# A change to a kernel

A Trainium2 kernel in Tile. Each change is traced through the code before it is run; then its result is given, and at the end why.

## The inputs

From the reference program:

~~~python
D_MODEL = 2048
BATCH = 1
SEQ = 256
DEPTH = 2
C_A = 512
H_B = 16
HEAD_DIM = 64
C_B = H_B * HEAD_DIM
C_C = 512
POOL_WINDOWS = (2, 4, 8, 16)
N_POOL_GROUPS = len(POOL_WINDOWS)
C_G = C_C // N_POOL_GROUPS
MIX_WIDTH = C_A + C_B + C_C
IN_WIDTH = 2 * C_A + 3 * C_B + C_C
CONV_WIDTH = 31
CONV_HALF = CONV_WIDTH // 2
DILATED_PATTERNS = ((128, 1), (512, 4), (2048, 16))
ATTN_BLOCK = 64
ROT_DIM = HEAD_DIM // 4
ROPE_THETA = 500000.0
FFN_HIDDEN = int(math.ceil((8 * D_MODEL / 3) / 256) * 256)
EPS = 1e-6
NEG = -1e30
kernel_name = "hybrid_conv_dilatedattn_pool_encoder"
_drawn_inputs = setup_inputs
def setup_inputs(seed: int = 0) -> dict:
    key = jax.random.key(seed)
    ks = jax.random.split(key, 20)
    f32 = jnp.float32
    def nrm(k, shape, scale):
        return jax.random.normal(k, shape, f32) * scale
    def gain(k, shape):
        return 1.0 + 0.05 * jax.random.normal(k, shape, f32)
    return {
        "x": jax.random.normal(ks[0], (BATCH, SEQ, D_MODEL), f32),
        "w_in": nrm(ks[1], (DEPTH, D_MODEL, IN_WIDTH), D_MODEL ** -0.5),
        "conv_w": nrm(ks[2], (DEPTH, CONV_WIDTH, C_A), CONV_WIDTH ** -0.5),
        "conv_b": nrm(ks[3], (DEPTH, C_A), 0.02),
        "conv_ln_g": gain(ks[4], (DEPTH, C_A)),
        "conv_ln_b": nrm(ks[5], (DEPTH, C_A), 0.02),
        "pool_w": nrm(ks[6], (DEPTH, N_POOL_GROUPS, C_G, C_G), C_G ** -0.5),
        "pool_scale": gain(ks[7], (DEPTH, C_C)),
        "g_mix": gain(ks[8], (DEPTH, MIX_WIDTH)),
        "w_out": nrm(ks[9], (DEPTH, MIX_WIDTH, D_MODEL), MIX_WIDTH ** -0.5),
        "g_pre_mix": gain(ks[10], (DEPTH, D_MODEL)),
        "g_post_mix": gain(ks[11], (DEPTH, D_MODEL)),
        "g_pre_ffn": gain(ks[12], (DEPTH, D_MODEL)),
        "g_post_ffn": gain(ks[13], (DEPTH, D_MODEL)),
        "w_gate": nrm(ks[14], (DEPTH, D_MODEL, FFN_HIDDEN), D_MODEL ** -0.5),
        "w_up": nrm(ks[15], (DEPTH, D_MODEL, FFN_HIDDEN), D_MODEL ** -0.5),
        "w_down": nrm(ks[16], (DEPTH, FFN_HIDDEN, D_MODEL), FFN_HIDDEN ** -0.5),
    }
def setup_inputs(seed=0):
    import zlib
    import numpy as np
    out = dict(_drawn_inputs(seed))
    spreads = {}
    factors = {'conv_ln_b': 4.083}
    for name, (base, spread) in spreads.items():
        noise = np.random.default_rng([zlib.crc32(name.encode()), seed]).standard_normal(out[name].shape)
        drawn = base * np.exp(spread * noise) if base else spread * noise
        out[name] = __import__('jax').numpy.asarray(drawn.astype(out[name].dtype))
    for name, factor in factors.items():
        out[name] = (out[name] * factor).astype(out[name].dtype)
    return out
~~~

## The kernel

This version passes the check below.

~~~python
from contextlib import ExitStack
import concourse.bass as bass
import concourse.tile as tile
from concourse import mybir
from concourse._compat import with_exitstack
F32 = mybir.dt.float32
F32R = mybir.dt.float32r
AF = mybir.ActivationFunctionType
ALU = mybir.AluOpType
AX = mybir.AxisListType
P = 128
S = 256
NT = S // P
D = 2048
KD = D // P
DEPTH = 2
C_A = 512
C_B = 1024
HALF_B = C_B // 2
HD = 64
ROT = 16
NHH = HALF_B // HD
FFN = 5632
CW = 31
CPAD = CW // 2
EPS = 1e-6
NB = 512
WIN_POOL = (2, 4, 8, 16)
LAG = 4
AHEAD = 3
RING = 8
RAW = 5
WARM = 3
@with_exitstack
def hybrid_encoder_kernel(
    ctx: ExitStack,
    tc: tile.TileContext,
    x, w_in, conv_w, conv_b, conv_ln_g, conv_ln_b, pool_w, pool_scale, g_mix,
    w_out, g_pre_mix, g_post_mix, g_pre_ffn, g_post_ffn, w_gate, w_up, w_down,
    c_ident, c_mask, c_rope, c_pool, out,
):
    nc = tc.nc
    ctx.enter_context(tc.manual_schedule())
    cst = ctx.enter_context(tc.tile_pool(name="cst", bufs=1))
    xp = ctx.enter_context(tc.tile_pool(name="xp", bufs=1))
    s4 = ctx.enter_context(tc.tile_pool(name="s4", bufs=22))
    s2 = ctx.enter_context(tc.tile_pool(name="s2", bufs=4))
    sm = ctx.enter_context(tc.tile_pool(name="sm", bufs=4))
    rawp = ctx.enter_context(tc.tile_pool(name="rawp", bufs=RAW))
    hlp = ctx.enter_context(tc.tile_pool(name="hlp", bufs=RING))
    acc0 = ctx.enter_context(tc.tile_pool(name="acc0", bufs=2, space=bass.MemoryType.PSUM))
    acc1 = ctx.enter_context(tc.tile_pool(name="acc1", bufs=2, space=bass.MemoryType.PSUM))
    trp = ctx.enter_context(tc.tile_pool(name="trp", bufs=2, space=bass.MemoryType.PSUM))
    scp = ctx.enter_context(tc.tile_pool(name="scp", bufs=1, space=bass.MemoryType.PSUM))
    pop = ctx.enter_context(tc.tile_pool(name="pop", bufs=1, space=bass.MemoryType.PSUM))
    accp = (acc0, acc1)
    class Job:
        def __init__(self, w, c0, kts, stat, done):
            self.w, self.c0, self.kts, self.stat, self.done = w, c0, kts, stat, done
            self.ps = [None, None]
    groups = []
    segments = []
    def add_jobs(jobs):
        for job in jobs:
            n = len(job.kts)
            for i in range(0, n, 2):
                groups.append((job, i))
    raw_t = {}
    hl_t = {}
    ptr = {"dma": 0, "prep": 0}
    def emit_dma(g):
        job, i = groups[g]
        k0 = job.kts[i][0]
        assert job.kts[i + 1][0] == k0 + 1
        t = rawp.tile([P, 2, NB], F32, tag="raw", name="raw")
        nc.sync.dma_start(
            t,
            job.w[k0 * P : (k0 + 2) * P, job.c0 : job.c0 + NB].rearrange(
                "(k p) n -> p k n", p=P
            ),
        )
        raw_t[g] = t
    def emit_prep(g):
        raw = raw_t.pop(g)
        hl = hlp.tile([P, 2, 2, NB], F32R, tag="hl", name="hl")
        if g == 0:
            nc.vector.tensor_copy(hl[:, 0], raw)
        else:
            nc.scalar.activation(hl[:, 0], raw, AF.Copy)
        nc.vector.tensor_tensor(hl[:, 1], raw, hl[:, 0].bitcast(F32), ALU.subtract)
        hl_t[g] = hl
    def pump(limit, tail):
        while ptr["prep"] < min(limit, len(groups)) and ptr["prep"] < tail + RING:
            while ptr["dma"] < min(ptr["prep"] + RAW, len(groups)):
                emit_dma(ptr["dma"])
                ptr["dma"] += 1
            emit_prep(ptr["prep"])
            ptr["prep"] += 1
    def emit_mm(g, t):
        job, i = groups[g]
        n = len(job.kts)
        if i == 0:
            job.ps[t] = accp[t].tile([P, NB], F32, tag=f"acc{t}", name=f"acc{t}")
        ps = job.ps[t]
        hl = hl_t[g]
        for j in range(2):
            xh, xl = job.stat(t, job.kts[i + j][1])
            first = i + j == 0
            last = i + j == n - 1
            nc.tensor.matmul(ps, xh, hl[:, 0, j], start=first, stop=False)
            nc.tensor.matmul(ps, xh, hl[:, 1, j], start=False, stop=False)
            nc.tensor.matmul(ps, xl, hl[:, 0, j], start=False, stop=last)
        if t == 1:
            hl_t.pop(g)
        if i + 2 >= n:
            job.ps[t] = None
            job.done(t, ps)
    tasks = []
    clock = {"step": 0}
    def spawn(gen, delay=0):
        tasks.append([clock["step"] + delay, gen])
    def run_tasks():
        i = 0
        while i < len(tasks):
            due, gen = tasks[i]
            if due <= clock["step"]:
                try:
                    w = next(gen)
                    tasks[i][0] = clock["step"] + (w or 1)
                except StopIteration:
                    tasks.pop(i)
                    continue
            i += 1
        clock["step"] += 1
    def rsqrt_mean(ss, n, cols, name):
        tot = ss
        if cols > 1:
            tot = sm.tile([P, 1], F32, tag="tot", name="tot")
            nc.vector.tensor_reduce(tot, ss, AX.X, ALU.add)
        ms = sm.tile([P, 1], F32, tag="ms", name="ms")
        nc.gpsimd.tensor_scalar(ms, tot, 1.0 / n, EPS, ALU.mult, ALU.add)
        rs = sm.tile([P, 1], F32, tag=name, name=name)
        nc.gpsimd.tensor_tensor(rs, ms, half_neg, ALU.pow)
        return rs
    def sumsq(dst, src):
        junk = s2.tile([P, NB], mybir.dt.bfloat16, tag="junk", name="junk", bufs=1)
        nc.scalar.activation(junk, src, AF.Square, accum_out=dst)
    def transpose4(srcs, dst, gcol):
        pst = trp.tile([P, 4, P], F32, tag="tr", name="tr")
        for j in range(4):
            nc.tensor.transpose(pst[:, j], srcs[j], ident)
        if gcol is None:
            nc.scalar.activation(dst[:, 0], pst, AF.Copy)
            nc.vector.tensor_tensor(dst[:, 1], pst, dst[:, 0].bitcast(F32), ALU.subtract)
        else:
            for j in range(4):
                g = gT[:, gcol + j : gcol + j + 1]
                nc.scalar.activation(dst[:, 0, j], pst[:, j], AF.Copy, scale=g)
            for j in range(4):
                g = gT[:, gcol + j : gcol + j + 1]
                nc.vector.scalar_tensor_tensor(
                    dst[:, 1, j], pst[:, j], g, dst[:, 0, j].bitcast(F32),
                    ALU.mult, ALU.subtract,
                )
    def blocks4(ap):
        return [ap[:, j * P : (j + 1) * P] for j in range(4)]
    def hl_tile(name):
        return s4.tile([P, 2, 4, P], F32R, tag="s4", name=name)
    def buf4(name, shape=(P, NT, NB)):
        return s4.tile(list(shape), F32, tag="s4", name=name)
    xT = {}
    yT = {}
    fT = {}
    rs_in = {}
    def stat_of(store):
        def stat(t, k):
            tl = store[t, k // 4]
            return tl[:, 0, k % 4], tl[:, 1, k % 4]
        return stat
    def xT_first(t, b):
        d = hl_tile("xT")
        transpose4(blocks4(xt[t, b]), d, 4 * b)
        xT[t, b] = d
    outs = {}
    oss = {}
    gpost = {}
    gpre = {}
    xg = {}
    def load_gain(src, l, dst):
        for h in range(2):
            g = s4.tile([P, 2, NB], F32, tag="s4", name="gain")
            nc.sync.dma_start(
                g, src[l, h * 1024 : (h + 1) * 1024].rearrange("(a n) -> a n", a=2)
                .partition_broadcast(P)
            )
            dst[h] = g
    def out_chunk_final(t, n):
        o = outs[n][:, t]
        if n == 0:
            oss[t] = sm.tile([P, 4], F32, tag=f"oss{t}", name="oss")
        sumsq(oss[t][:, n : n + 1], o)
        if n < 3:
            gain_chunk(t, n)
    def gain_chunk(t, n, eng=nc.gpsimd):
        o = outs[n][:, t]
        eng.tensor_tensor(o, o, gpost[n // 2][:, n % 2], ALU.mult)
    rs_post = {}
    def residual_scale(t):
        rs_post[t] = rsqrt_mean(oss[t], D, 4, f"rsp{t}")
    def x_update(t, n):
        nc.vector.scalar_tensor_tensor(
            xt[t, n], outs[n][:, t], rs_post[t], xt[t, n], ALU.mult, ALU.add
        )
    def x_gain(t, n, eng):
        g = s2.tile([P, NB], F32, tag="s2", name="xg")
        eng.tensor_tensor(g, xt[t, n], gpre[n // 2][:, n % 2], ALU.mult)
        xg[t, n] = g
    def x_store(t, n):
        nc.sync.dma_start(
            out[0, t * P : (t + 1) * P, n * NB : (n + 1) * NB], xt[t, n]
        )
    def xT_next(t, n):
        d = hl_tile("xT")
        transpose4(blocks4(xg.pop((t, n))), d, None)
        xT[t, n] = d
    ssx = {}
    def pre_sumsq(t, ns):
        if 0 in ns:
            ssx[t] = sm.tile([P, 4], F32, tag="ssx", name="ssx")
        for n in ns:
            sumsq(ssx[t][:, n : n + 1], xt[t, n])
    def pre_scale(t):
        ss = ssx[t]
        rs_in[t] = rsqrt_mean(ss, D, 4, f"rsin{t}")
    def mixer_jobs(l):
        st = {}
        bc = {}
        def load_layer():
            lnp = s4.tile([P, 2, NB], F32, tag="s4", name="lnp")
            nc.sync.dma_start(lnp[:, 0], conv_ln_g[l].partition_broadcast(P))
            nc.sync.dma_start(lnp[:, 1], conv_ln_b[l].partition_broadcast(P))
            pq = s4.tile([P, 2, NB], F32, tag="s4", name="pq")
            psc = pq[:, 0]
            nc.sync.dma_start(psc, pool_scale[l].partition_broadcast(P))
            pw = pq[:, 1].rearrange("p (g d) -> p g d", g=4)
            nc.sync.dma_start(pw, pool_w[l].rearrange("g c d -> c g d"))
            pm = []
            for t in range(NT):
                m = s4.tile([P, 4, S], F32, tag="s4", name="pm")
                nc.sync.dma_start(m, c_pool[:, t * P : (t + 1) * P].rearrange("g p s -> p g s"))
                pm.append(m)
            bc.update(lnp=lnp, psc=psc, pw=pw, pm=pm)
        def gate_done(t, ps):
            if t == 0:
                st["sig"] = buf4("sig")
            nc.scalar.activation(st["sig"][:, t], ps, AF.Sigmoid, scale=rs_in[t])
        def a_done(t, ps):
            if t == 0:
                st["h"] = buf4("h")
                st["hT"] = buf4("hT", (P, 4, S))
            nc.vector.scalar_tensor_tensor(
                st["h"][:, t], ps, rs_in[t], st["sig"][:, t], ALU.mult, ALU.mult
            )
            spawn(a_transpose(t), 2)
        def a_transpose(t):
            pst = trp.tile([P, 4, P], F32, tag="tr", name="tr")
            for j in range(4):
                nc.tensor.transpose(pst[:, j], st["h"][:, t, j * P : (j + 1) * P], ident)
            nc.scalar.activation(
                st["hT"][:, :, t * P : (t + 1) * P], pst, AF.Copy
            )
            if t == NT - 1:
                spawn(conv_task(), 1)
            return
            yield
        def conv_task():
            acc = buf4("cacc", (P, 4, S))
            n = 0
            for k in [CPAD] + [k for k in range(CW) if k != CPAD]:
                lo, hi = max(0, CPAD - k), min(S, S + CPAD - k)
                for c in range(4):
                    w = cwT[:, c, l * CW + k : l * CW + k + 1]
                    src = st["hT"][:, c, lo + k - CPAD : hi + k - CPAD]
                    if k == CPAD:
                        b = gT[:, G_CB + l * 4 + c : G_CB + l * 4 + c + 1]
                        nc.vector.tensor_scalar(acc[:, c], src, w, b, ALU.mult, ALU.add)
                    else:
                        nc.vector.scalar_tensor_tensor(
                            acc[:, c, lo:hi], src, w, acc[:, c, lo:hi], ALU.mult, ALU.add
                        )
                    n += 1
                    if n % 7 in (0, 3):
                        yield
            yA = buf4("yA")
            st["yA"] = yA
            for t in range(NT):
                yield 2
                pst = trp.tile([P, 4, P], F32, tag="tr", name="tr")
                for c in range(4):
                    nc.tensor.transpose(pst[:, c], acc[:, c, t * P : (t + 1) * P], ident)
                yield
                bs = sm.tile([P, 6], F32, tag="bs", name="bs")
                nc.vector.bn_stats(bs, pst.rearrange("p a b -> p (a b)"))
                mv = sm.tile([P, 2], F32, tag="mv", name="mv")
                nc.vector.bn_aggr(mv, bs)
                ve = sm.tile([P, 1], F32, tag="ve", name="ve")
                nc.gpsimd.tensor_scalar(ve, mv[:, 1:2], EPS, None, ALU.add)
                rstd = sm.tile([P, 1], F32, tag="rstd", name="rstd")
                nc.gpsimd.tensor_tensor(rstd, ve, half_neg, ALU.pow)
                yield
                y = yA[:, t]
                nc.vector.tensor_scalar(
                    y, pst.rearrange("p a b -> p (a b)"), mv[:, 0:1], rstd,
                    ALU.subtract, ALU.mult,
                )
                nc.gpsimd.tensor_tensor(y, y, bc["lnp"][:, 0], ALU.mult)
                nc.gpsimd.tensor_tensor(y, y, bc["lnp"][:, 1], ALU.add)
            yield 1
            for t in range(NT):
                nc.scalar.activation(yA[:, t], yA[:, t], AF.Silu)
            for t in range(NT):
                y = yA[:, t]
                ss = sm.tile([P, 1], F32, tag="ssA", name="ssA")
                sumsq(ss, y)
                rs = rsqrt_mean(ss, C_A, 1, "rsA")
                yield
                nc.scalar.activation(y, y, AF.Copy, scale=rs)
                yield
                d = hl_tile("yTA")
                transpose4(blocks4(y), d, G_MX + l * KD)
                yT[t, 0] = d
        def pool_done(t, ps):
            if t == 0:
                st["u"] = buf4("u")
            nc.scalar.activation(st["u"][:, t], ps, AF.Copy, scale=rs_in[t])
            if t == NT - 1:
                spawn(pool_task(), 2)
        def pool_task():
            pT = buf4("pT", (P, 4, S))
            for hf in range(2):
                pst = trp.tile([P, 2, S], F32, tag="tr", name="tr")
                for gi in range(2):
                    g = 2 * hf + gi
                    for t in range(NT):
                        nc.tensor.matmul(
                            pst[:, gi], st["u"][:, t, g * P : (g + 1) * P],
                            bc["pm"][t][:, g], start=t == 0, stop=t == NT - 1,
                        )
                nc.scalar.activation(pT[:, 2 * hf : 2 * hf + 2], pst, AF.Copy)
                yield
            yC = buf4("yC")
            yield
            for t in range(NT):
                pst = trp.tile([P, 4, P], F32, tag="tr", name="tr")
                for g in range(4):
                    nc.tensor.matmul(
                        pst[:, g], pT[:, g, t * P : (t + 1) * P], bc["pw"][:, g],
                        start=True, stop=True,
                    )
                y = yC[:, t]
                nc.vector.tensor_tensor(
                    y, pst.rearrange("p a b -> p (a b)"), bc["psc"], ALU.mult
                )
                ss = sm.tile([P, 1], F32, tag="ssC", name="ssC")
                sumsq(ss, y)
                rs = rsqrt_mean(ss, C_A, 1, "rsC")
                yield 2
                nc.scalar.activation(y, y, AF.Copy, scale=rs)
                yield
                d = hl_tile("yTC")
                transpose4(blocks4(y), d, G_MX + l * KD + 12)
                yT[t, 3] = d
        ysq = {}
        def qk_done(which, hf):
            def done(t, ps):
                if t == 0:
                    st[which, hf] = buf4(which)
                    st[which + "T", hf] = [
                        s4.tile([P, 4, S], F32R, tag="s4", name=which + "T") for _ in range(2)
                    ]
                z = st[which, hf][:, t]
                nc.scalar.activation(z, ps, AF.Copy, scale=rs_in[t])
                zr = z.rearrange("p (h e) -> p h e", e=HD)[:, :, :ROT]
                tab = sm.tile([P, 2, NHH, ROT], F32, tag="rtmp", name="rtmp", bufs=1)
                for c in range(2):
                    cb = rope[:, t, c].unsqueeze(1).to_broadcast([P, NHH, ROT])
                    nc.gpsimd.tensor_tensor(tab[:, c], zr, cb, ALU.mult)
                hr = ROT // 2
                nc.gpsimd.tensor_tensor(
                    zr[:, :, :hr], tab[:, 0, :, :hr], tab[:, 1, :, hr:], ALU.subtract
                )
                nc.gpsimd.tensor_tensor(
                    zr[:, :, hr:], tab[:, 0, :, hr:], tab[:, 1, :, :hr], ALU.add
                )
                spawn(qk_transpose(which, hf, t), 3)
            return done
        def qk_transpose(which, hf, t):
            pst = trp.tile([P, 4, P], F32, tag="tr", name="tr")
            for j in range(4):
                nc.tensor.transpose(
                    pst[:, j], st[which, hf][:, t, j * P : (j + 1) * P], ident
                )
            hi, lo = (a[:, :, t * P : (t + 1) * P] for a in st[which + "T", hf])
            nc.scalar.activation(hi, pst, AF.Copy)
            nc.vector.tensor_tensor(lo, pst, hi.bitcast(F32), ALU.subtract)
            return
            yield
        def v_done(hf):
            def done(t, ps):
                if t == 0:
                    st["v", hf] = buf4("v")
                nc.scalar.activation(st["v", hf][:, t], ps, AF.Copy, scale=rs_in[t])
            return done
        def head_task(hf, h):
            qT, kT, v = st["qT", hf], st["kT", hf], st["v", hf]
            pr, r0 = h // 2, (h % 2) * HD
            if h == 0:
                st["yB", hf] = buf4("yB")
            if h % 4 == 0:
                st["den", hf, h // 4] = sm.tile([P, NT, 4], F32, tag="den", name="den")
            den = st["den", hf, h // 4]
            sc = scp.tile([P, NT, S], F32, tag="sc", name="sc")
            pt = s2.tile([P, NT, S], F32, tag="s2", name="pt")
            mx = sm.tile([P, NT], F32, tag="mx", name="mx")
            for t in range(NT):
                for i, (a, b) in enumerate(((0, 0), (0, 1), (1, 0))):
                    nc.tensor.matmul(
                        sc[:, t], qT[a][r0 : r0 + HD, pr, t * P : (t + 1) * P],
                        kT[b][r0 : r0 + HD, pr], start=i == 0, stop=i == 2,
                    )
            for t in range(NT):
                nc.vector.tensor_tensor_reduce(
                    pt[:, t], sc[:, t], mask[:, t], 1.0, -3.0e38, ALU.add, ALU.max,
                    accum_out=mx[:, t : t + 1],
                )
            nmx = sm.tile([P, NT], F32, tag="nmx", name="nmx")
            nc.gpsimd.tensor_scalar(nmx, mx, -(HD ** -0.5), None, ALU.mult)
            yield
            for t in range(NT):
                nc.scalar.activation(
                    pt[:, t], pt[:, t], AF.Exp, bias=nmx[:, t : t + 1], scale=HD ** -0.5,
                    accum_out=den[:, t, h % 4 : h % 4 + 1],
                )
            yield
            pst = trp.tile([P, NT, S], F32, tag="tr", name="tr")
            for kt in range(NT):
                for t in range(NT):
                    nc.tensor.transpose(
                        pst[:, kt, t * P : (t + 1) * P], pt[:, t, kt * P : (kt + 1) * P], ident
                    )
            pT = s2.tile([P, NT, S], F32, tag="s2", name="pT")
            nc.scalar.activation(pT, pst, AF.Copy)
            yield 2
            if h % 4 == 0:
                st["po", hf] = pop.tile([P, NT, 4, HD], F32, tag="po", name="po")
            po = st["po", hf]
            for t in range(NT):
                for kt in range(NT):
                    nc.tensor.matmul(
                        po[:, t, h % 4], pT[:, kt, t * P : (t + 1) * P],
                        v[:, kt, h * HD : (h + 1) * HD], start=kt == 0, stop=kt == NT - 1,
                    )
            if h % 4 == 3:
                q4 = h // 4
                rden = sm.tile([P, NT, 4], F32, tag="rden", name="rden")
                nc.vector.reciprocal(rden, den)
                for t in range(NT):
                    nc.vector.tensor_tensor(
                        st["yB", hf][:, t, q4 * 256 : (q4 + 1) * 256].rearrange(
                            "p (h e) -> p h e", e=HD
                        ),
                        po[:, t],
                        rden[:, t].unsqueeze(2).to_broadcast([P, 4, HD]),
                        ALU.mult,
                    )
                if q4 == 1:
                    spawn(yB_task(hf), 2)
        def yB_task(hf):
            for t in range(NT):
                if hf == 0:
                    ysq[t] = sm.tile([P, 2], F32, tag=f"ysq{t}", name="ysq")
                y = st["yB", hf][:, t]
                sumsq(ysq[t][:, hf : hf + 1], y)
                d = hl_tile("yTB")
                transpose4(blocks4(y), d, G_MX + l * KD + 4 + 4 * hf)
                yT[t, 1 + hf] = d
                if hf == 1:
                    rs_b[t] = rsqrt_mean(ysq[t], C_B, 2, f"rsB{t}")
                yield
        rs_b = {}
        def attn_task(hf, pace):
            for h in range(NHH):
                spawn(head_task(hf, h))
                yield pace[h % len(pace)]
        def v_last(hf, pace):
            base = v_done(hf)
            def done(t, ps):
                base(t, ps)
                if t == NT - 1:
                    spawn(attn_task(hf, pace), 1)
            return done
        def k_last(hf, pace):
            base = qk_done("k", hf)
            def done(t, ps):
                base(t, ps)
                if t == NT - 1:
                    spawn(attn_task(hf, pace), 5)
            return done
        kin = [(k, k) for k in range(KD)]
        sx = stat_of(xT)
        q0, k0, v0, p0 = 1024, 2048, 3072, 4096
        wl = w_in[l]
        jobs = [
            Job(wl, C_A, kin, sx, gate_done),
            Job(wl, 0, kin, sx, a_done),
            Job(wl, p0, kin, sx, pool_done),
            Job(wl, q0, kin, sx, qk_done("q", 0)),
            Job(wl, k0, kin, sx, qk_done("k", 0)),
            Job(wl, v0, kin, sx, v_last(0, (2,))),
            Job(wl, q0 + HALF_B, kin, sx, qk_done("q", 1)),
            Job(wl, k0 + HALF_B, kin, sx, k_last(1, (1, 2))),
            Job(wl, v0 + HALF_B, kin, sx, v_done(1)),
        ]
        sy = stat_of(yT)
        def ac_done(n):
            def done(t, ps):
                if t == 0:
                    outs[n] = buf4("out")
                nc.scalar.activation(outs[n][:, t], ps, AF.Copy)
            return done
        def b_done(n):
            def done(t, ps):
                o = outs[n][:, t]
                nc.vector.scalar_tensor_tensor(o, ps, rs_b[t], o, ALU.mult, ALU.add)
                out_chunk_final(t, n)
            return done
        ac = [(k, k) for k in (12, 13, 14, 15, 0, 1, 2, 3)]
        bb = [(k, k) for k in range(4, 12)]
        for n in range(4):
            jobs.append(Job(w_out[l], n * NB, ac, sy, ac_done(n)))
        for n in range(4):
            jobs.append(Job(w_out[l], n * NB, bb, sy, b_done(n)))
        return jobs, load_layer
    def ffn_jobs(l):
        sx = stat_of(xT)
        kin = [(k, k) for k in range(KD)]
        sg = {}
        jobs = []
        parts = ((0, 1, 2, 3), (4, 5, 6, 7), (8, 9, 10))
        def gate_done(t, ps):
            sg[t] = s2.tile([P, NB], F32, tag="s2", name="sg")
            nc.scalar.activation(sg[t], ps, AF.Silu, scale=rs_in[t])
        def up_done(c):
            def done(t, ps):
                f = sg.pop(t)
                nc.vector.scalar_tensor_tensor(f, ps, rs_in[t], f, ALU.mult, ALU.mult)
                def tr():
                    d = hl_tile("fT")
                    transpose4(blocks4(f), d, None)
                    fT[t, c] = d
                    return
                    yield
                spawn(tr(), 1)
            return done
        def stat_f(c0):
            def stat(t, k):
                tl = fT[t, c0 + k // 4]
                return tl[:, 0, k % 4], tl[:, 1, k % 4]
            return stat
        def down_done(pi, n):
            def done(t, ps):
                if pi == 0 and t == 0:
                    outs[n] = buf4("out")
                o = outs[n][:, t]
                if pi == 0:
                    nc.scalar.activation(o, ps, AF.Copy)
                else:
                    nc.vector.tensor_tensor(o, ps, o, ALU.add)
                if pi == len(parts) - 1:
                    out_chunk_final(t, n)
            return done
        for pi, cs in enumerate(parts):
            for c in cs:
                jobs.append(Job(w_gate[l], c * NB, kin, sx, gate_done))
                jobs.append(Job(w_up[l], c * NB, kin, sx, up_done(c)))
            kts = [(cs[0] * 4 + k, k) for k in range(4 * len(cs))]
            for n in range(4):
                jobs.append(Job(w_down[l], n * NB, kts, stat_f(cs[0]), down_done(pi, n)))
        return jobs
    seg_info = []
    for l in range(DEPTH):
        jobs, load_layer = mixer_jobs(l)
        a = len(groups)
        add_jobs(jobs)
        seg_info.append(
            (a, len(groups), load_layer, (g_post_mix, l), (g_pre_ffn, l))
        )
        a = len(groups)
        add_jobs(ffn_jobs(l))
        nxt = (g_pre_mix, l + 1) if l + 1 < DEPTH else None
        seg_info.append((a, len(groups), None, (g_post_ffn, l), nxt))
    warm = s2.tile([P, NB], F32, tag="s2", name="warm")
    nc.vector.memset(warm, 0.0)
    tbl = cst.tile([P, 1], F32, name="tbl")
    nc.gpsimd.memset(tbl, 0.0)
    nc.scalar.activation(tbl, tbl, AF.Sigmoid)
    wps = scp.tile([P, NB], F32, tag="sc", name="wps")
    for i in range(WARM):
        nc.tensor.matmul(wps, warm[:, :P], warm, start=True, stop=True)
    half_neg = cst.tile([P, 1], F32, name="half_neg")
    nc.gpsimd.memset(half_neg, -0.5)
    xt = {}
    for t in range(NT):
        for n in range(4):
            xt[t, n] = xp.tile([P, NB], F32, tag=f"x{t}{n}", name=f"x{t}{n}")
    def load_x(t, n):
        nc.sync.dma_start(
            xt[t, n], x[0, t * P : (t + 1) * P, n * NB : (n + 1) * NB]
        )
    ident = cst.tile([P, P], F32, name="ident")
    g0row = s2.tile([P, P], F32, tag="s2", name="g0row")
    nc.sync.dma_start(ident, c_ident)
    nc.scalar.dma_start(g0row[:KD], g_pre_mix[0].rearrange("(k p) -> k p", p=P))
    for n in range(4):
        for t in range(NT):
            load_x(t, n)
            g = 2 * n + t
            if g < RAW:
                emit_dma(g)
    ptr["dma"] = RAW
    G_MX, G_CB, NG = KD, KD + DEPTH * KD, KD + DEPTH * KD + DEPTH * 4
    gT = cst.tile([P, NG], F32, name="gT")
    cwT = cst.tile([P, 4, DEPTH * CW], F32, name="cwT")
    mask = cst.tile([P, NT, S], F32, name="mask")
    rope = cst.tile([P, NT, 2, ROT], F32, name="rope")
    def setup_gains():
        pst = trp.tile([P, 4, P], F32, tag="tr", name="tr")
        nc.tensor.transpose(pst[:, 0, :KD], g0row[:KD], ident[:KD, :KD])
        nc.vector.tensor_copy(gT[:, :KD], pst[:, 0, :KD])
    rows = {}
    def load_setup():
        grow = s2.tile([P, P], F32, tag="s2", name="grow")
        cwrow = s2.tile([P, C_A], F32, tag="s2", name="cwrow")
        nc.sync.dma_start(grow[: DEPTH * KD], g_mix.rearrange("l (k p) -> (l k) p", p=P))
        nc.sync.dma_start(
            grow[DEPTH * KD : DEPTH * (KD + 4)], conv_b.rearrange("l (k p) -> (l k) p", p=P)
        )
        nc.sync.dma_start(cwrow[: DEPTH * CW], conv_w.rearrange("l k c -> (l k) c"))
        nc.sync.dma_start(rope, c_rope.rearrange("(t p) c r -> p t c r", p=P))
        nc.sync.dma_start(mask, c_mask.rearrange("(t p) k -> p t k", p=P))
        rows.update(grow=grow, cwrow=cwrow)
    def setup_rest():
        grow = rows["grow"]
        m = DEPTH * (KD + 4)
        pst = trp.tile([P, 4, P], F32, tag="tr", name="tr")
        nc.tensor.transpose(pst[:, 0, :m], grow[:m], ident[:m, :m])
        nc.vector.tensor_copy(gT[:, KD:NG], pst[:, 0, :m])
    def setup_conv():
        cwrow = rows["cwrow"]
        pst = trp.tile([P, 4, P], F32, tag="tr", name="tr")
        n = DEPTH * CW
        for c in range(4):
            nc.tensor.transpose(pst[:, c, :n], cwrow[:n, c * P : (c + 1) * P], ident[:n, :n])
        nc.vector.tensor_copy(cwT, pst[:, :, :n])
    setup_gains()
    for si, (g0, g1, load_layer, post, pre) in enumerate(seg_info):
        n = g1 - g0
        first_seg = si == 0
        last_seg = si == len(seg_info) - 1
        p1 = g0
        if first_seg:
            pump(g0 + 1, g0)
            xT_first(0, 0)
            xT_first(1, 0)
            pump(g0 + 2, g0)
        for s in range(n + LAG):
            t0 = g0 + s
            t1 = t0 - (1 if first_seg and s < 12 else LAG)
            if 7 <= s < n - 1:
                pump(t0 + 1 + AHEAD, p1)
            if s == n - 22:
                load_gain(*post, gpost)
                if pre is not None:
                    load_gain(*pre, gpre)
            if not last_seg and s == n + LAG - 1:
                xT_next(0, 0)
            if s < n:
                emit_mm(t0, 0)
            if s == n - 1:
                residual_scale(0)
            while p1 < g1 and p1 <= t1:
                emit_mm(p1, 1)
                p1 += 1
            if s == n - 1:
                if last_seg:
                    gain_chunk(0, 3, nc.vector)
                    for c in range(4):
                        x_update(0, c)
                        x_store(0, c)
                else:
                    gain_chunk(0, 3)
                    x_update(0, 0)
                    x_gain(0, 0, nc.vector)
                    x_update(0, 1)
                    x_gain(0, 1, nc.gpsimd)
                    x_update(0, 2)
                    x_gain(0, 2, nc.gpsimd)
                    pump(g1 + AHEAD, p1)
            if s == n + LAG - 1:
                if last_seg:
                    gain_chunk(1, 3, nc.vector)
                    residual_scale(1)
                    o = outs[2][:, 1]
                    nc.scalar.activation(o, o, AF.Copy, scale=rs_post[1])
                    nc.gpsimd.tensor_tensor(xt[1, 2], o, xt[1, 2], ALU.add)
                    for c in (0, 1, 3):
                        x_update(1, c)
                        x_store(1, c)
                    x_store(1, 2)
                else:
                    residual_scale(1)
                    x_update(0, 3)
                    gain_chunk(1, 3)
                    xT_next(0, 1)
            if first_seg:
                if s < 6:
                    xT_first(s % 2, s // 2 + 1)
                    pump(t0 + 3, p1)
                if s == 6:
                    pump(t0 + 4, p1)
                if s == 1:
                    load_setup()
                if s == 8:
                    setup_rest()
                if s == 10:
                    setup_conv()
                if s == 6:
                    pre_sumsq(0, range(4))
                    pre_scale(0)
                if s == 7:
                    pre_sumsq(1, range(4))
                    pre_scale(1)
            else:
                if s == 0:
                    x_update(1, 0)
                    x_gain(1, 0, nc.gpsimd)
                    x_gain(0, 3, nc.gpsimd)
                    pump(t0 + 4, p1)
                    xT_next(0, 2)
                if s == 1:
                    x_update(1, 1)
                    x_gain(1, 1, nc.gpsimd)
                    pump(t0 + 4, p1)
                if s == 2:
                    xT_next(1, 0)
                    x_update(1, 2)
                    x_gain(1, 2, nc.gpsimd)
                if s == 3:
                    xT_next(0, 3)
                    pump(t0 + 3, p1)
                    x_update(1, 3)
                    x_gain(1, 3, nc.gpsimd)
                if s in (4, 5, 6):
                    xT_next(1, s - 3)
                    pump(t0 + 3, p1)
                if s in (5, 6):
                    pre_sumsq(0, (2 * s - 10, 2 * s - 9))
                if s == 6:
                    pre_scale(0)
                if s in (8, 9):
                    pre_sumsq(1, (2 * s - 16, 2 * s - 15))
                if s == 9:
                    pre_scale(1)
            if load_layer is not None and s == 8:
                load_layer()
            run_tasks()
    assert not tasks
_INS = ["x", "w_in", "conv_w", "conv_b", "conv_ln_g", "conv_ln_b", "pool_w", "pool_scale",
        "g_mix", "w_out", "g_pre_mix", "g_post_mix", "g_pre_ffn", "g_post_ffn", "w_gate",
        "w_up", "w_down"]
_OUTS = [((1, 256, 2048), "float32")]
def _constants():
    import numpy as np
    ident = np.eye(P, dtype=np.float32)
    pos = np.arange(S)
    d = pos[None, :] - pos[:, None]
    cnt = (np.abs(d) <= 64).astype(np.int64) + (d % 4 == 0) + (d % 16 == 0)
    mask = np.where(cnt > 0, 8.0 * np.log(np.maximum(cnt, 1)), -1e30).astype(np.float32)
    half = ROT // 2
    inv = np.float32(500000.0) ** (-np.arange(0, ROT, 2, dtype=np.float32) / np.float32(ROT))
    ang = (pos.astype(np.float32)[:, None] * inv.astype(np.float32)[None, :]).astype(np.float32)
    rope = np.zeros((S, 2, ROT), np.float32)
    for i, f in enumerate((np.cos, np.sin)):
        rope[:, i, :half] = f(ang)
        rope[:, i, half:] = f(ang)
    pool = np.zeros((4, S, S), np.float32)
    for g, win in enumerate(WIN_POOL):
        for q in range(S):
            lo, hi = max(q - win // 2, 0), min(q + win - win // 2, S)
            pool[g, lo:hi, q] = 1.0 / (hi - lo)
            pool[g, q, q] -= 1.0
    return {"c_ident": ident, "c_mask": mask, "c_rope": rope, "c_pool": pool}
def kernel(**inputs):
    import numpy as _np
    import concourse.bacc as _bacc
    import concourse.tile as _tile
    from concourse import mybir as _mybir
    from concourse.bass_utils import run_bass_kernel_spmd as _run
    nc = _bacc.Bacc("TRN2", target_bir_lowering=False, num_devices=1)
    arrays, args = {}, []
    feeds = [(name, inputs[name]) for name in _INS] + list(_constants().items())
    for name, value in feeds:
        a = _np.ascontiguousarray(value)
        arrays[f"in_{name}_dram"] = a
        args.append(nc.dram_tensor(f"in_{name}_dram", a.shape, _mybir.dt.from_np(a.dtype), kind="ExternalInput").ap())
    for i, (shape, dtype) in enumerate(_OUTS):
        dt = _mybir.dt.from_np(_np.dtype(dtype))
        args.append(nc.dram_tensor(f"out_{i}_dram", shape, dt, kind="ExternalOutput").ap())
    with _tile.TileContext(nc) as tc:
        hybrid_encoder_kernel(tc, *args)
    r = _run(nc, [arrays], core_ids=[0])
    return r.results[0]["out_0_dram"]
~~~

## The check

Each version is built for the chip and then run in the instruction-level simulator with its race detector on. The run must end, and the outputs must be finite and agree with the reference within bounds. A version can fail by a data race, a semaphore race, a deadlock, NaN or inf, wrong values, a read of memory that it has not written, or a refusal by the build. The simulator fills memory that was never written with NaN and refuses most reads of bytes that still belong to an earlier tile. Tile gives a tile its slot at its first write; tiles of one tag take their slots in the order in which the code first writes them, while other ready work may be reordered; a deadlock over slots is found when the kernel is built. The race detector takes semaphore waits and drains, with what follows from them, as order. Queue order serves between TensorE's matmuls and transposes, except in the row-tile case below; on another engine it does not order a compute instruction's write after an earlier compute instruction's read, whatever the distance. It also counts as data races, when nothing orders them, two engines on one PSUM bank and 32-partition quadrant, reads included; two matmuls from different row tiles of one tiling mode into one bank and quadrant; and two Pool instructions in which different Q7 cores both read or both write the same 16 partitions, the cores being counted from each operand's start partition. A wait on an engine's compute instruction covers its earlier compute instructions. Most reads of SBUF or PSUM bytes last written under another tensor's name are refused, padding included.

## Change 1, to the kernel above

~~~diff
--- before.py
+++ after.py
@@ -29,7 +29,7 @@
 LAG = 4
 AHEAD = 3
 RING = 8
-RAW = 5
+RAW = 4
 WARM = 3
 @with_exitstack
 def hybrid_encoder_kernel(
@@ -43,8 +43,8 @@
     ctx.enter_context(tc.manual_schedule())
     cst = ctx.enter_context(tc.tile_pool(name="cst", bufs=1))
     xp = ctx.enter_context(tc.tile_pool(name="xp", bufs=1))
-    s4 = ctx.enter_context(tc.tile_pool(name="s4", bufs=22))
-    s2 = ctx.enter_context(tc.tile_pool(name="s2", bufs=4))
+    s4 = ctx.enter_context(tc.tile_pool(name="s4", bufs=20))
+    s2 = ctx.enter_context(tc.tile_pool(name="s2", bufs=8))
     sm = ctx.enter_context(tc.tile_pool(name="sm", bufs=4))
     rawp = ctx.enter_context(tc.tile_pool(name="rawp", bufs=RAW))
     hlp = ctx.enter_context(tc.tile_pool(name="hlp", bufs=RING))
@@ -170,6 +170,7 @@
         return s4.tile(list(shape), F32, tag="s4", name=name)
     xT = {}
     yT = {}
+    yB = {}
     fT = {}
     rs_in = {}
     def stat_of(store):
@@ -370,7 +371,6 @@
                 d = hl_tile("yTC")
                 transpose4(blocks4(y), d, G_MX + l * KD + 12)
                 yT[t, 3] = d
-        ysq = {}
         def qk_done(which, hf):
             def done(t, ps):
                 if t == 0:
@@ -408,20 +408,22 @@
         def v_done(hf):
             def done(t, ps):
                 if t == 0:
-                    st["v", hf] = buf4("v")
-                nc.scalar.activation(st["v", hf][:, t], ps, AF.Copy, scale=rs_in[t])
+                    st["v", hf] = [
+                        s4.tile([P, NT, NB], F32R, tag="s4", name="v") for _ in range(2)
+                    ]
+                hi, lo = (a[:, t] for a in st["v", hf])
+                nc.scalar.activation(hi, ps, AF.Copy, scale=rs_in[t])
+                nc.vector.scalar_tensor_tensor(
+                    lo, ps, rs_in[t], hi.bitcast(F32), ALU.mult, ALU.subtract
+                )
             return done
         def head_task(hf, h):
             qT, kT, v = st["qT", hf], st["kT", hf], st["v", hf]
             pr, r0 = h // 2, (h % 2) * HD
-            if h == 0:
-                st["yB", hf] = buf4("yB")
-            if h % 4 == 0:
-                st["den", hf, h // 4] = sm.tile([P, NT, 4], F32, tag="den", name="den")
-            den = st["den", hf, h // 4]
             sc = scp.tile([P, NT, S], F32, tag="sc", name="sc")
             pt = s2.tile([P, NT, S], F32, tag="s2", name="pt")
             mx = sm.tile([P, NT], F32, tag="mx", name="mx")
+            den = sm.tile([P, NT], F32, tag="den", name="den")
             for t in range(NT):
                 for i, (a, b) in enumerate(((0, 0), (0, 1), (1, 0))):
                     nc.tensor.matmul(
@@ -439,8 +441,14 @@
             for t in range(NT):
                 nc.scalar.activation(
                     pt[:, t], pt[:, t], AF.Exp, bias=nmx[:, t : t + 1], scale=HD ** -0.5,
-                    accum_out=den[:, t, h % 4 : h % 4 + 1],
-                )
+                    accum_out=den[:, t : t + 1],
+                )
+            yield
+            rden = sm.tile([P, NT], F32, tag="rden", name="rden")
+            nc.vector.reciprocal(rden, den)
+            nc.gpsimd.tensor_tensor(
+                pt, pt, rden.unsqueeze(2).to_broadcast([P, NT, S]), ALU.mult
+            )
             yield
             pst = trp.tile([P, NT, S], F32, tag="tr", name="tr")
             for kt in range(NT):
@@ -448,45 +456,58 @@
                     nc.tensor.transpose(
                         pst[:, kt, t * P : (t + 1) * P], pt[:, t, kt * P : (kt + 1) * P], ident
                     )
-            pT = s2.tile([P, NT, S], F32, tag="s2", name="pT")
-            nc.scalar.activation(pT, pst, AF.Copy)
+            pT = [s2.tile([P, NT, S], F32R, tag="s2", name="pT") for _ in range(2)]
+            nc.scalar.activation(pT[0], pst, AF.Copy)
+            nc.vector.tensor_tensor(pT[1], pst, pT[0].bitcast(F32), ALU.subtract)
             yield 2
-            if h % 4 == 0:
-                st["po", hf] = pop.tile([P, NT, 4, HD], F32, tag="po", name="po")
+            if h % 2 == 0:
+                st["po", hf] = pop.tile([P, 2, S], F32, tag="po", name="po")
             po = st["po", hf]
-            for t in range(NT):
-                for kt in range(NT):
+            n = 0
+            for kt in range(NT):
+                for a, b in ((0, 0), (0, 1), (1, 0)):
                     nc.tensor.matmul(
-                        po[:, t, h % 4], pT[:, kt, t * P : (t + 1) * P],
-                        v[:, kt, h * HD : (h + 1) * HD], start=kt == 0, stop=kt == NT - 1,
+                        po[:, h % 2], v[a][:, kt, pr * P : (pr + 1) * P], pT[b][:, kt],
+                        start=n == 0, stop=n == 5,
                     )
-            if h % 4 == 3:
-                q4 = h // 4
-                rden = sm.tile([P, NT, 4], F32, tag="rden", name="rden")
-                nc.vector.reciprocal(rden, den)
+                    n += 1
+            if h % 2 == 0:
+                return
+            if pr == 0:
+                yB[hf] = [s4.tile([P, 4, S], F32R, tag="s4", name="yB") for _ in range(2)]
+            hi, lo = yB[hf]
+            col = G_MX + l * KD + 4 + 4 * hf + pr
+            sq = sqp[0] if (hf, pr) == (0, 0) else sqp[1]
+            rows = [slice(e * HD, (e + 1) * HD) for e in range(2)]
+            for e, r in enumerate(rows):
+                nc.scalar.activation(
+                    hi[r, pr], po[r, e], AF.Copy, scale=gT[r, col : col + 1]
+                )
+            for e, r in enumerate(rows):
+                nc.scalar.activation(sq[r], po[r, e], AF.Square)
+            for e, r in enumerate(rows):
+                nc.vector.scalar_tensor_tensor(
+                    lo[r, pr], po[r, e], gT[r, col : col + 1], hi[r, pr].bitcast(F32),
+                    ALU.mult, ALU.subtract,
+                )
+            if sq is sqp[1]:
+                nc.gpsimd.tensor_tensor(sqp[0], sqp[0], sq, ALU.add)
+            if hf == 1 and pr == 3:
+                yield 2
+                ssb = scp.tile([P, NT], F32, tag="sc", name="ssb")
                 for t in range(NT):
-                    nc.vector.tensor_tensor(
-                        st["yB", hf][:, t, q4 * 256 : (q4 + 1) * 256].rearrange(
-                            "p (h e) -> p h e", e=HD
-                        ),
-                        po[:, t],
-                        rden[:, t].unsqueeze(2).to_broadcast([P, 4, HD]),
-                        ALU.mult,
+                    nc.tensor.matmul(
+                        ssb[:, t : t + 1], sqp[0][:, t * P : (t + 1) * P], ones,
+                        start=True, stop=True,
                     )
-                if q4 == 1:
-                    spawn(yB_task(hf), 2)
-        def yB_task(hf):
-            for t in range(NT):
-                if hf == 0:
-                    ysq[t] = sm.tile([P, 2], F32, tag=f"ysq{t}", name="ysq")
-                y = st["yB", hf][:, t]
-                sumsq(ysq[t][:, hf : hf + 1], y)
-                d = hl_tile("yTB")
-                transpose4(blocks4(y), d, G_MX + l * KD + 4 + 4 * hf)
-                yT[t, 1 + hf] = d
-                if hf == 1:
-                    rs_b[t] = rsqrt_mean(ysq[t], C_B, 2, f"rsB{t}")
-                yield
+                ms = sm.tile([P, NT], F32, tag="msb", name="msb")
+                nc.vector.tensor_scalar(ms, ssb, 1.0 / C_B, EPS, ALU.mult, ALU.add)
+                rs = sm.tile([P, NT], F32, tag="rsb", name="rsb")
+                nc.gpsimd.tensor_tensor(
+                    rs, ms, half_neg.to_broadcast([P, NT]), ALU.pow
+                )
+                for t in range(NT):
+                    rs_b[t] = rs[:, t : t + 1]
         rs_b = {}
         def attn_task(hf, pace):
             for h in range(NHH):
@@ -521,7 +542,12 @@
             Job(wl, k0 + HALF_B, kin, sx, k_last(1, (1, 2))),
             Job(wl, v0 + HALF_B, kin, sx, v_done(1)),
         ]
-        sy = stat_of(yT)
+        def sy(t, k):
+            if 4 <= k < 12:
+                hi, lo = (a[:, k % 4, t * P : (t + 1) * P] for a in yB[k // 4 - 1])
+                return hi, lo
+            tl = yT[t, k // 4]
+            return tl[:, 0, k % 4], tl[:, 1, k % 4]
         def ac_done(n):
             def done(t, ps):
                 if t == 0:
@@ -609,6 +635,9 @@
         nc.tensor.matmul(wps, warm[:, :P], warm, start=True, stop=True)
     half_neg = cst.tile([P, 1], F32, name="half_neg")
     nc.gpsimd.memset(half_neg, -0.5)
+    ones = cst.tile([P, 1], F32, name="ones")
+    nc.gpsimd.memset(ones, 1.0)
+    sqp = [cst.tile([P, S], F32, name=f"sq{i}") for i in range(2)]
     xt = {}
     for t in range(NT):
         for n in range(4):
~~~

### Trace

1. Hunks, in order.
 - `RAW` 5→4: `rawp` loses one 4096 B slot.
 - `s4` bufs 22→20, `s2` bufs 4→8.
 - New dict `yB`; `ysq` is dropped.
 - `v_done`: `v` becomes two F32R tiles (hi, lo) under tag `s4`.
 - `head_task`: `den` is now per head [P, 2]. The probabilities are divided on Pool before the transpose. `pT` is split into two F32R `s2` tiles.
 - `po` becomes [P, 2, 256], with channels on partitions. `yB` becomes two F32R `s4` tiles per half. The squares go to `sqp`, and a ones-matmul into tag `sc` gives `rs_b`.
 - `yB_task` is removed, with its `yTB` tiles and transposes.
 - `sy` reads `yB` for k 4..11.
 - New constants `ones` and `sqp[0..1]` in `cst`.

2. `RAW`. The opening loop emits a dma for `g < RAW`, now 0..3, and `ptr["dma"] = RAW` agrees. `pump` keeps dma at most prep+4, so four raw slots suffice. Closed.

3. SBUF space per partition. `rawp` gives −4096, `s4` −2·4096, `s2` +4·2048. `sqp` adds 2·1024, `ones` one small padded slot. The `sm` tags swap small ones for small ones. The net is about −2 KiB, so it fits. PSUM banks: 2+2+2+1+1 = 8, with `po` at 2·256·4 = 2048 B, one bank. Closed.

4. Operands of the new PV. `v[a][:, kt, pr*P:(pr+1)*P]` is 128 tokens by 128 channels, and `pT[b][:, kt]` is 128 by 256; both are F32R. The output `po[:, h % 2]` is 128 by 256. Head parity e occupies channel rows e·64..e·64+63, and the evacuation reads `po[r, e]` with those rows, so the useful half is picked. The group runs n = 0..5, with start at 0 and stop at 5. The second group in the bank starts after the first has closed, so clearing the bits loses no partial sum. Closed.

5. Normalisation. `rden` multiplies `pt` before transposing, and each row t has its own sum. `half_neg.to_broadcast([P, NT])` and `rden.unsqueeze(2)` are ordinary access patterns. Pool reads only SBUF here, since `ms` and `sqp` are SBUF tiles. Legal.

6. `sqp`. For (hf, pr) = (0,0) the two Square activations write all 128 rows of `sqp[0]`. Later pairs write `sqp[1]` and add it in. At layer 1 the first pair overwrites `sqp[0]`. The ones-matmul reads columns t·128..t·128+127 and sums over channels, giving per-token sums over 8 pairs × 128 = 1024 channels, which matches `1.0 / C_B`. Closed.

7. Timing of `rs_b`. k of half 1 finishes t=1 at s=67 and the attention starts at 72. With pace (1,2) head 7 starts at 82, reaches PV at 87, and `yield 2` gives 89. `b_done(0)` runs for t=0 at s=91. The bb matmuls begin at 88, after `yB[1]` pr 3 is written at 87. Is the dict filled in time? Yes.

8. Does tag `s4` fit 20 slots, given `v` and `yB` doubled? A mixer segment has 9 input jobs of 8 groups each. `done(0)` comes at s = 7, 15, 23, 31, 39, 47, 55, 63, 71, and `done(1)` four steps later. `xT` holds 8 slots until the v1 matmuls.
 - s=8: `lnp`, `pq`, two `pm`. s=15: `h`, `hT`. s=22: `cacc`. `sig` and `h` are gone by 21.
 - The pool path: `u` at 23, `pT` at 29, `yC` at 32, the two `yTC` at 35 and 38. After 38 only the two `yTC` remain of it, and `pq` and `pm` are finished.
 - q half 0: `q` at 31, its two `qT` at 34, `q` free at 38.
 - After 38: xT 8, lnp 1, hT 1, cacc 1, qT 2, yTC 2 = 15.
 - k half 0: `k` at 39 (16), `kT` two at 42 (18), `k` free at 46 (17).
 - s=47: `v` now takes two: 19.
 - s=55: `q` of half 1: 20. All slots are taken.

9. What frees before the next first write? `conv_task` starts at 22. Over n = 1..124 it yields at n%7 = 0 (17 times) and n%7 = 3 (18 times), 35 yields, so its last operations run at 57 and `hT` frees: 19. At 58 `qk_transpose("q", 1, 0)` first writes `hi` (20) and then `lo` (21). The live set then is xT 8, lnp, cacc, qT/kT of half 0 4, yTC 2, v 2, q 1, plus qT 2 = 21 against 20.

10. Is the count trustworthy against the passing code? With 22 slots and single `v` and `yB`, the peak comes at s=66 when kT of half 1 is written: xT 8, yA 1, qT0/kT0 4, yTC 2, v 1, yB 1, qT1 2, k 1, kT1 2 = 22. That is exactly the old `bufs=22`, so the method agrees with a passing version. At the same point the changed code needs 8+1+4+2+2+2+2+1+2 = 24 against 20.

11. Could other ready work free a slot for `lo` at 58?
 - `xT` waits for the k1 and v1 matmuls. v1 needs an accumulator bank, and those banks are released by k1's `done`, which first writes `k` in `s4`, later in the tag's order than `lo`.
 - `cacc` needs two transposes (s=59 and 63) through `trp`. One `trp` slot is held by the `pst` that `lo` reads. The t=0 `pst` of the convolution is released only by the write of `yA`, itself a later `s4` tile. So the t=1 transpose gets no `trp` slot.
 - `q` of half 1 needs its t=1 transpose, also through `trp`.
 - `lnp` is read only after `yA` is written. `yTC` is read only by the output jobs.
 - qT/kT/v of half 0 need head 7. The heads need `trp` for their transposes and `po`, whose release needs `yB`, again a later `s4` tile.
 Every holder waits on something behind `lo`. Suspicion confirmed: a cycle over slots.

12. Remaining places. `s2` with 8 slots has fewer than 8 holders per overlapping heads: `pt` lives from step 0 to 3 and two `pT` from 3 to 5, about 5 in all. The new PSUM readers of `po` on ScalarE and VectorE touch one bank, ordered by the automatic bank dependencies. Nothing found there.

13. Weighing. Numerics, space and PSUM close. The slot demand on `s4` is 21 at s=58 and 24 at s=66 against 20, and no release can come first under in-order first writes. The forecast is a deadlock over slots found when the kernel is built. A smaller doubt is a builder refusal of one of the new operand forms, for which no line gives grounds.

Verdict before the run: it deadlocks (chance of passing: 6 in 100).

### Result

The version deadlocked.

~~~text
DeadlockException: Deadlock detected!
Tile qT_1567 (needed by I-1694, InstTensorTensor from kernel.py::405) is waiting for a slot of tag 's4' of pool 's4' (bufs=20); all of that tag's slots are held by cacc_716, kT_1166, kT_1167, lnp_461, qT_1566, qT_914, qT_915, q_1565, v_1360, v_1361, xT_146, xT_160, xT_186, xT_218, xT_256, xT_287, xT_318, xT_349, yTC_1043, yTC_1133.
Tile raw_1765 (needed by I-1766, InstDMACopy from kernel.py::76) is waiting for a slot of tag 'raw' (without tag= or offset=, a tile's tag is its name) of pool 'rawp' (bufs=4); all of that tag's slots are held by raw_1595, raw_1633, raw_1671, raw_1712.
If the tiles on a line above must be live at the same time, raise bufs= for their tag or give some of them another tag.
  line 848, in kernel: with _tile.TileContext(nc) as tc:
~~~

## Trying a fix

Steps 9 and 11 found it: `qT_1567`, the second qT tile, is the 21st for `bufs=20`, and the message's twenty holders are exactly step 9's list. `raw_1765` is starved behind it. Recounted, `yA` at s=61 raises the demand to 24, which the repair must supply.

~~~diff
--- before.py
+++ after.py
@@ -29,5 +29,5 @@
 LAG = 4
 AHEAD = 3
-RING = 8
+RING = 6
 RAW = 4
 WARM = 3
@@ -44,5 +44,5 @@
     cst = ctx.enter_context(tc.tile_pool(name="cst", bufs=1))
     xp = ctx.enter_context(tc.tile_pool(name="xp", bufs=1))
-    s4 = ctx.enter_context(tc.tile_pool(name="s4", bufs=20))
+    s4 = ctx.enter_context(tc.tile_pool(name="s4", bufs=24))
     s2 = ctx.enter_context(tc.tile_pool(name="s2", bufs=8))
     sm = ctx.enter_context(tc.tile_pool(name="sm", bufs=4))
~~~

Demand is 24 at s=61 with `yA` and at s=63 with `k`; kT of half 1 comes after some `xT` are free. Four slots cost 16384 B, which two `hl` slots of 8192 B return. With `RING` at 6, `pump` still reaches t0+1 when `p1` is t0−4, and at s=n−2 reaches the segment's last group. The count has no slack, and a race or refusal the deadlock hid may show; a pass is likelier. Chance of passing: 80 in 100.

The patched version passed the check.

The run confirms that 24 slots and a `RING` of 6 suffice; the patched version was not run on a chip. The patch cures the fault. It gives up the cut of `s4` and part of the weight prefetch: with `p1` at t0−4, `pump` stops at t0+1, short of t0+3. Neither hunk was tested alone. "exactly step 9's list" is inexact: that list has 21, and the holders are it without the waiting tile.

## Why change 1 failed

The rule, slots given at the first write in code order, comes from the check's text: the tiles of a tag that are live at a first write must fit its `bufs`, unless a holder's last reader can run earlier. Before the change, `bufs=22` covered single `v` and `yB`; by count the peak was 22, at step 62, when `yB` was written before `q` of half 1 was freed.

The trace in hindsight. Steps 8 and 9 decided it.

False words:
- Step 8, "`done(1)` four steps later": in the first segment the lag is 1 while `s < 12`, so the first job's `done(1)` comes at step 8. The later jobs do lag by four, and the count at step 58 is unchanged.
- Step 8, "s=15: `h`, `hT`": hT is first written at step 17.
- Step 10, "the peak comes at s=66": `xT[0, 0]` is last read at step 65, so seven xT remain and the sums there are 21 and 23. The passing kernel's 22 is reached at step 62; the changed code's 24 at step 61. Step 13 repeats the false 24 at `s=66`.
- Step 11, "those banks are released by k1's `done`": each accumulator pool has two banks, and q1's `done`, which needs only the q slot already granted, frees the one v1 can take. xT is more likely held because the weight stream stops, as the raw line suggests.
- Step 12, "about 5 in all": in code order six `s2` tiles are live at step 79, still under eight.

The patched version's pass bears out the trace's closed points on numerics, space and PSUM in the simulator. No second fault showed.

To carry over. When a change splits long-lived tiles into hi/lo pairs or lowers the tag's `bufs`, list the live tiles at each first write in step order. Calibrate that count on the passing kernel. Where it exceeds `bufs`, check whether enough holders have last readers that can run without waiting on the blocked tile or a later tile of the tag.
